# A change to a kernel

A Trainium2 kernel in raw Bass for eight cores. Each change is traced through the code before it is run; then its result is given, and at the end why.

## The inputs

From the reference program:

~~~python
D_MODEL = 1024
BATCH = 8
SEQ = 2048
DEPTH = 2
DEC_BATCH = 32
DEC_SEQ = 8
PAST_LEN = 8192
PAGE_SIZE = 128
N_A_LAYERS = DEPTH // 2
N_B_LAYERS = DEPTH - N_A_LAYERS
EPS = 1e-6
FFN_DIM = 2688
GLA_HEADS = 4
GLA_DK = D_MODEL // 2 // GLA_HEADS
GLA_DV = D_MODEL // GLA_HEADS
GLA_RANK = 16
GLA_TAU = 16.0
GLA_CHUNK = 64
GLA_QK = GLA_HEADS * GLA_DK
GLA_V = GLA_HEADS * GLA_DV
GLA_IN = 2 * GLA_QK + GLA_V + GLA_RANK + GLA_V
HEAD_DIM = 64
N_KV_HEADS = 4
HEADS_PER_GROUP = 4
DIL_GROUPS = ((128, 1), (512, 4), (2048, 16))
N_GROUPS = len(DIL_GROUPS)
N_Q_HEADS = N_GROUPS * HEADS_PER_GROUP
MAX_WINDOW = max(w for w, _ in DIL_GROUPS)
Q_BLOCK = 128
ROPE_THETA = 10000.0
kernel_name = 'yoco_gla_dilated_window_decoder_step'
def setup_inputs(seed: int = 0) -> dict:
    key = jax.random.key(seed)
    ks = jax.random.split(key, 19)
    def nrm(k, shape, scale):
        return jax.random.normal(k, shape, jnp.float32) * scale
    win_len = min(MAX_WINDOW, PAST_LEN)
    return {
        'x_prompt': nrm(ks[0], (BATCH, SEQ, D_MODEL), 1.0),
        'x_sample': nrm(ks[1], (DEC_BATCH, DEC_SEQ, D_MODEL), 1.0),
        'state_gla': nrm(ks[2], (N_A_LAYERS, DEC_BATCH, GLA_HEADS, GLA_DK, GLA_DV), 0.5),
        'cache_k_win': nrm(ks[3], (DEC_BATCH, win_len, N_KV_HEADS, HEAD_DIM), 1.0),
        'cache_v_win': nrm(ks[4], (DEC_BATCH, win_len, N_KV_HEADS, HEAD_DIM), 1.0),
        'norm_gains': 1.0 + nrm(ks[5], (DEPTH, 3, D_MODEL), 0.05),
        'ffn_w_in': nrm(ks[6], (DEPTH, 2, D_MODEL, 2 * FFN_DIM), D_MODEL ** -0.5),
        'ffn_w_out': nrm(ks[7], (DEPTH, 2, FFN_DIM, D_MODEL), FFN_DIM ** -0.5),
        'gla_w_in': nrm(ks[8], (N_A_LAYERS, D_MODEL, GLA_IN), D_MODEL ** -0.5),
        'gla_w_gate2': nrm(ks[9], (N_A_LAYERS, GLA_RANK, GLA_QK), GLA_RANK ** -0.5),
        'gla_b_gate': 2.0 + nrm(ks[10], (N_A_LAYERS, GLA_QK), 0.5),
        'gla_out_norm': 1.0 + nrm(ks[11], (N_A_LAYERS, GLA_DV), 0.05),
        'gla_w_out': nrm(ks[12], (N_A_LAYERS, GLA_V, D_MODEL), GLA_V ** -0.5),
        'kv_norm': 1.0 + nrm(ks[13], (D_MODEL,), 0.05),
        'kv_w': nrm(ks[14], (D_MODEL, 2 * N_KV_HEADS * HEAD_DIM), D_MODEL ** -0.5),
        'k_norm': 1.0 + nrm(ks[15], (HEAD_DIM,), 0.05),
        'attn_w_q': nrm(ks[16], (N_B_LAYERS, D_MODEL, N_Q_HEADS * HEAD_DIM), D_MODEL ** -0.5),
        'q_norm': 1.0 + nrm(ks[17], (N_B_LAYERS, HEAD_DIM), 0.05),
        'attn_w_out': nrm(ks[18], (N_B_LAYERS, N_Q_HEADS * HEAD_DIM, D_MODEL), (N_Q_HEADS * HEAD_DIM) ** -0.5),
    }
~~~

## The kernel

This version passes the check below. Parts that the changes do not touch are left out, as marked.

~~~python
import numpy as np
import concourse.bass as bass
import concourse.mybir as mybir
from concourse.bass_utils import run_bass_kernel_spmd
F32 = mybir.dt.float32
BF16 = mybir.dt.bfloat16
I32 = mybir.dt.int32
AF = mybir.ActivationFunctionType
ALU = mybir.AluOpType
AX = mybir.AxisListType
ENGS = ("pe", "act", "dve", "pool", "sp")
BCAP = {"f": 4, "n": 1, "m": 5}
EPS = 1e-6
SP, PL, ACT, DVE, PE = "sp", "pool", "act", "dve", "pe"
def sl_(start, n, step=1):
    return slice(start, start + (n - 1) * step + 1, step)
class Buf:
    def __init__(self, lo, hi, before):
        self.lo, self.hi, self.before = lo, hi, before
        self.keys = set()
class View:
    def __init__(self, bank, ap, steps=()):
        self.bank, self.ap, self.steps = bank, ap, tuple(steps)
# ... lines 24 to 28 left out
    def rearrange(self, spec, **k):
        return self.then(lambda a: a.rearrange(spec, **k))
# ... lines 31 to 36 left out
class Sched:
# ... lines 38 to 49 left out
        self.ps = []
    def buf(self, lo, hi):
        before = set()
# ... lines 53 to 61 left out
    def bank(self, cls):
        self.bclass.append(cls)
        self.btouch.append([])
        self.nbank += 1
        return self.nbank - 1
# ... lines 67 to 70 left out
    def op(self, eng, fn, reads=(), writes=(), dur=0.1, dma=None, nbytes=0):
        reads, writes = list(reads), list(writes)
        for r in list(reads):
            if r[0] == "ps":
                reads.remove(r)
                writes.append(r)
        i = len(self.ops)
        for k in set(writes):
            if k[0] == "ps":
                self.btouch[k[1]].append(i)
        deps = set()
        for k in reads + writes:
            if isinstance(k[0], Buf) and k not in k[0].keys:
                k[0].keys.add(k)
                deps |= k[0].before
        for r in reads:
            if r in self.lastw:
                deps.add(self.lastw[r])
        for w in writes:
            if w in self.lastw:
                deps.add(self.lastw[w])
            deps.update(self.readers.get(w, ()))
        deps.discard(i)
        self.ops.append((eng, fn, deps, dur, dma, nbytes, self.rank))
        for r in reads:
            self.readers.setdefault(r, []).append(i)
        for w in writes:
            self.lastw[w] = i
            self.readers[w] = []
        return i
# ... lines 101 to 117 left out
        last = [()] * n
# ... lines 119 to 122 left out
        nb = len(self.ps)
# ... lines 124 to 162 left out
        for _ in range(n):
# ... lines 164 to 205 left out
    def emit(self):
# ... lines 207 to 240 left out
        while remaining:
            moved = False
            for e in ENGS:
                while nexti[e] < len(seq[e]):
# ... lines 245 to 267 left out
                    prog[e].append((sorted(waits.items()), fn, (semobj[s], inc)))
# ... lines 269 to 272 left out
        fin = [(s, v) for s, v in total.items() if s != self.sem[SP].name]
        prog[SP].append((fin, None, None))
        with nc.Block() as block:
            def mk(ename):
                def body(e):
                    for waits, fn, inc in prog[ename]:
                        for s, v in waits:
                            e.wait_ge(semobj[s], v)
                        if fn is not None:
                            ins = fn(e)
                            ins.then_inc(inc[0], inc[1])
# ... lines 284 to 289 left out
B_ID, B_LE, B_GE, B_ONE, B_RM, B_SM, B_MN, B_MS, B_HI, B_END = 0, 128, 256, 384, 512, 640, 736, 832, 864, 866
F_SCP, F_SCS, F_SQ, F_END = 0, 256, 288, 292
# ... lines 292 to 326 left out
def build_rope():
    half = 32
# ... lines 329 to 332 left out
KA, KB_ = 11, 10
NWF, NWM = 4, 3
MIXB = 63872
QSC = float(128 ** -0.5)
MAGIC = 1597463007
def build():
    nc = bass.Bass("TRN2", target_bir_lowering=False)
    def din(name, shape):
# ... lines 341 to 347 stand in the diff
    wfi = din("wfi", [4, 21, 128, 2048]); wfo0 = din("wfo0", [4, 8, 128, KA * 128]); wfo1 = din("wfo1", [4, 8, 128, KB_ * 128])
    wglr = din("wglr", [128, 128]); wgqk = din("wgqk", [4, 128, 2048]); wgv = din("wgv", [4, 128, 2048]); wgr = din("wgr", [4, 128, 2048])
    gla_g2 = din("gla_w_gate2", [16, 512]); wgo = din("wgo", [4, 128, 2048])
    wkv = din("wkv", [2, 128, 2048]); wq = din("wq", [3, 128, 2048]); wo = din("wo", [4, 128, 1536])
    cbd = din("cb", [128, B_END]); cfd = din("cf", [128, F_END]); rope = din("rope", [128, 2, 2080])
    y_p = dout("y_p", [128, 8, 2048]); y_s = dout("y_s", [128, 8, 32])
    stp_o = dout("stp", [4, 128, 256]); sts_o = dout("sts", [4, 128, 4, 256])
# ... lines 355 to 361 stand in the diff
    wF = A("wF", [128, NWF, 2048], BF16)
    wM = A("wM", [128, NWM, 2048], BF16)
    CB = A("CB", [128, B_END], BF16)
    CF = A("CF", [128, F_END], F32)
    G = A("G", [128, 64], F32)
    Gx = A("Gx", [128, 8], F32)
    wg2 = A("wg2", [16, 512], BF16)
# ... lines 369 to 375 left out
    S.ps = [nc.alloc_psum_tensor(f"ps{b}", [128, 512], F32)[:, :] for b in range(8)]
    ctr = {"sm": 0, "sf": 0, "wf": 0, "wm": 0, "th": 0}
    bank, PSV, R = S.bank, S.view, S.real
    class Mix:
        def __init__(self, off=0):
            self.off = off
        def take(self, shape, dt):
            n = int(np.prod(shape[1:]))
            w = n if dt == F32 else (n + 1) // 2
            lo, hi = self.off, self.off + w
# ... lines 386 to 395 left out
    def mmt(n, k=1):
        return k * (max(n * 0.4167, 22) + 3) / 1e3
    def mm(out, pairs, reads, writes, start=True):
        def fn(e):
            ins = None
            for i, (l, r) in enumerate(pairs):
                ins = e.matmul(R(out), lhsT=l, rhs=r, start=(start and i == 0), stop=(i == len(pairs) - 1))
            return ins
        n = int(np.prod(out.shape[1:]))
        S.op(PE, fn, reads, writes, dur=mmt(n, len(pairs)))
    def mml(items, reads, writes, dur):
        def fn(e):
            ins = None
            for (o, l, r, st) in items:
                ins = e.matmul(R(o), lhsT=l, rhs=r, start=st, stop=True, skip_group_check=True)
            return ins
        S.op(PE, fn, reads, writes, dur=dur)
    def fsz(ap):
        return int(np.prod(ap.shape[1:]))
    def a_act(out, in_, func, reads, writes, scale=1.0, bias=0.0):
        S.op(ACT, lambda e: e.activation(out=out, in_=R(in_), func=func, scale=scale, bias=bias), reads, writes,
             dur=0.19 + fsz(out) * 0.834e-3)
    def a_copy(out, in_, reads, writes):
        S.op(ACT, lambda e: e.copy(out=out, in_=R(in_)), reads, writes, dur=0.19 + fsz(out) * 0.834e-3)
    def v_tt(out, a, b, op, reads, writes, dur=None):
        S.op(DVE, lambda e: e.tensor_tensor(out=out, in0=R(a), in1=R(b), op=op), reads, writes, dur=dur or 0.08 + fsz(out) * 1.042e-3)
    def v_stt(out, a, s, b, o0, o1, reads, writes):
        S.op(DVE, lambda e: e.scalar_tensor_tensor(out=out, in0=R(a), scalar=s, in1=R(b), op0=o0, op1=o1), reads, writes,
             dur=0.08 + fsz(out) * 1.042e-3)
    def v_ts(out, a, s1, s2, o0, o1, reads, writes):
        if s2 is None:
            S.op(DVE, lambda e: e.tensor_scalar(out=out, in0=R(a), scalar1=s1, scalar2=None, op0=o0), reads, writes, dur=0.08 + fsz(out) * 1.042e-3)
        else:
            S.op(DVE, lambda e: e.tensor_scalar(out=out, in0=R(a), scalar1=s1, scalar2=s2, op0=o0, op1=o1), reads, writes, dur=0.08 + fsz(out) * 1.042e-3)
    def v_copy(out, in_, reads, writes):
        S.op(DVE, lambda e: e.tensor_copy(out=out, in_=R(in_)), reads, writes, dur=0.08 + fsz(out) * 1.042e-3)
    def dma(eng, out, in_, reads, writes, sem, nbytes):
        S.op(eng, lambda e: e.dma_start(out=out, in_=in_), reads, writes, dur=(1.0 if eng == PL else 0.08), dma=sem, nbytes=nbytes)
    MUL, ADD, SUB = ALU.mult, ALU.add, ALU.subtract
# ... lines 435 to 442 stand in the diff
        t = wF if ring == "wf" else wM
        sl = ctr[ring] % nsl
        ctr[ring] += 1
        dma(PL, t[:, sl, 0:width], src, early, [K(ring, sl)], f"{ring}{sl}", 128 * width * 4)
        return t[:, sl, :], K(ring, sl)
# ... lines 448 to 471 stand in the diff
        ctr[r] += 1
        k = K("sm", j)
        t = [sm[0:rows, j, q * 8:q * 8 + ncol] for q in range(5)]
        m, y, a, i0, i1 = t
        hi, lo = smb[0:rows, j, 0:ncol], smb[0:rows, j, 8:8 + ncol]
        v_ts(m, ps_in, scale, EPS, MUL, ADD, [K("ps", bkey)], [k])
        v_ts(i0.bitcast(I32), m.bitcast(I32), 1, None, ALU.logical_shift_right, None, [], [k])
        v_ts(y.bitcast(I32), i0.bitcast(I32), -1.0, float(MAGIC), MUL, ADD, [], [k])
        for _ in range(3):
            v_tt(a, y, y, MUL, [], [k])
            v_stt(a, a, -0.5, m, MUL, MUL, [], [k])
            v_stt(y, a, 1.5, y, ADD, MUL, [], [k])
        v_copy(hi, y, [], [k])
        v_tt(lo, y, hi, SUB, [], [k])
        return hi, lo, k
    def spread(b, hi, lo, k, n, nh=1):
        rows = min(n, 128)
        w = 128 // nh
        items = []
        for tt in range((n + 127) // 128):
            for q, src in enumerate((hi, lo)):
                for h in range(nh):
# ... lines 494 to 513 stand in the diff
        S.rank = -1
        for (c0, n) in subs:
# ... lines 516 to 534 stand in the diff
                    a_act(tv, pg, AF.Tanh, [K("ps", bg)], [tk], scale=0.5)
                    v_stt(tv, tv, 1.0, pg, ADD, MUL, [K("ps", bg)], [tk])
                    v_tt(act[:, jj, c0:c0 + n], tv, pu, MUL, [tk, K("ps", bu)], [K("act", jj, c0)])
            for m in range(8):
                wv, wk = load_w("wf", wout[li, m], nj * 128)
                v = w8(wv, nj, 128)
                for (c0, n) in subs:
                    b = bank("f")
# ... lines 543 to 552 stand in the diff
            ctxs = []
            for (c0, n) in group:
                smp = n == 32
                ntt, ntok = max(1, n // 128), min(128, n)
                X = dict(c0=c0, n=n, smp=smp, ntt=ntt, ntok=ntok, hT=M.take([128, 8, n], BF16), uT=M.take([128, 8, n], BF16),
                         glr=M.take([16, n], BF16), A=M.take([128, 2, n], F32), B=M.take([128, 2, n], F32), hb=[])
                one = [M.take([128, n], BF16), M.take([128, ntt, ntok], BF16)]
                for _ in range(2):
                    X["hb"].append(dict(q=M.take([128, n], BF16), k=M.take([128, n], BF16), kd=one[0],
                                        kt=M.take([128, ntt, 128], BF16), v=M.take([128, ntt, 256], BF16), a=one[1]))
# ... lines 563 to 569 left out
                ctxs.append(X)
            for X in ctxs:
                b = bank("m")
                norm(p, X["c0"], X["n"], 8, X["hT"][0], K(X["hT"][1]), sqM, "sqM", b)
            wv, wk = load_w("wm", wglr[:, :], 128)
            w = w8(wv, 8, 16)
# ... lines 576 to 596 stand in the diff
                for mm_ in range(2):
                    m = m2 * 2 + mm_
                    for X in ctxs:
                        c0, n = X["c0"], X["n"]
                        uT, uB = X["uT"]
# ... lines 602 to 608 stand in the diff
        n, (glr, glB), (Aa, AB), (Bb, BB) = X["n"], X["glr"], X["A"], X["B"]
        for q in range(2):
            b = bank("m")
            mm(PSV(b)[:, 0:n], [(wg2[0:16, (h + q) * 128:(h + q + 1) * 128], glr[0:16, :])], [K(glB), K("wg2")], [K("ps", b)])
            a_act(Aa[:, q, :], PSV(b)[:, 0:n], AF.Exp, [K("ps", b), K("Gx")], [K(AB, q)], scale=-1.0, bias=Gx[:, h + q:h + q + 1])
        ab, bb = [K(AB, 0), K(AB, 1)], [K(BB, 0), K(BB, 1)]
# ... lines 615 to 622 left out
    def gla_qk(X, h, w, wk):
        n, ntt, ntok = X["n"], X["ntt"], X["ntok"]
        hTm, hB = X["hT"]
        hh = h % 2
        EQ, EK = X["A"][0][:, hh, :], X["B"][0][:, hh, :]
        kEQ, kEK = K(X["A"][1], hh), K(X["B"][1], hh)
        H = X["hb"][hh]
# ... lines 630 to 638 stand in the diff
        bt = bank("m")
        pv = PSV(bt)[:, :].bitcast(BF16)[:, 0:512].rearrange("p (a d) -> p a d", a=4)
        def ft(e):
            ins = None
            for tt in range(ntt):
                ins = e.transpose(out=R(pv[0:ntok, tt, :]), in_=kd[:, tt * 128:tt * 128 + ntok], identity=identb)
            return ins
        S.op(PE, ft, [K(kdB), K("CB")], [K("ps", bt)], dur=mmt(128, ntt) + 0.1)
        a_copy(kt_[0:ntok, :, :], pv[0:ntok, 0:ntt, :], [K("ps", bt)], [K(ktB)])
    def gla_core(X, h, w, wk, Sst, SstB):
        n, ntt, ntok, smp = X["n"], X["ntt"], X["ntok"], X["smp"]
        hTm, hB = X["hT"]
        hh = h % 2
        EQ, kEQ = X["A"][0][:, hh, :], K(X["A"][1], hh)
        H = X["hb"][hh]
        (qT, qB), (kT, kB), (kt_, ktB), (vv, vB), (Am, AmB) = H["q"], H["k"], H["kt"], H["v"], H["a"]
        (Sb, SbB), (oT, oB), (sqo, sqB) = X["Sb"], X["o"], X["sqo"]
        for t2 in range(0, ntt, 2):
            bv = bank("m")
# ... lines 658 to 664 stand in the diff
            pa = PSV(ba)[:, :].rearrange("p (a t) -> p a t", a=4)
            mml([(pa[:, tt, :], kT[:, tt * 128:(tt + 1) * 128], qT[:, tt * 128:(tt + 1) * 128], True) for tt in range(4)],
                [K(kB), K(qB)], [K("ps", ba)], mmt(128, 4))
            v_tt(Am[:, :, :], pa, CB[:, B_LE:B_LE + 128].unsqueeze(1).to_broadcast([128, 4, 128]), MUL, [K("ps", ba), K("CB")], [K(AmB)])
            bks = [bank("m"), bank("m")]
            a_copy(Sb[:, 0, :], Sst[:, h, :], [K(SstB, h)], [K(SbB, 0)])
            for q in range(2):
                mml([(PSV(bks[q])[:, z * 256:(z + 1) * 256], kt_[:, q * 2 + z, :], vv[:, q * 2 + z, :], True) for z in range(2)],
                    [K(ktB), K(vB)], [K("ps", bks[q])], mmt(256, 2))
                for z in range(2):
                    tt = q * 2 + z
# ... lines 676 to 690 left out
        else:
# ... lines 692 to 717 left out
            a_copy(oT[:, :, :], pv2, [K("ps", bo)], [K(oB, 0), K(oB, 1)])
            a_act(sqo[:, :, :], pv2, AF.Square, [K("ps", bo)], [K(sqB, 0), K(sqB, 1)])
        bs = bank("m")
        items = []
        for tt in range(ntt):
# ... lines 723 to 729 stand in the diff
    def gla_gate_out(X, h, w, wk):
        n = X["n"]
        hTm, hB = X["hT"]
# ... lines 733 to 739 stand in the diff
    def fm_norm_rope(bp, n, gcol, tab, tabk, F, write):
        (sq, sqB_), (qn, qnB), (t1, t1B), (t2, t2B) = F
        raw = PSV(bp)[:, 0:n]
        pk = K("ps", bp)
        a_act(sq[:, 0:n], raw, AF.Square, [pk], [K(sqB_)])
        S.op(ACT, lambda e: e.activation(out=qn[:, 0:n], in_=R(raw), func=AF.Copy, scale=G[:, gcol:gcol + 1]), [pk, K("G")], [K(qnB)], dur=0.28 + n * 0.834e-3)
        v_stt(t1[:, 0:n], raw, G[:, gcol:gcol + 1], tab[:, 0, 0:n], MUL, MUL, [pk, K("G"), tabk], [K(t1B)])
        bs = bank("m")
        rows = min(n, 128)
        ntt = (n + 127) // 128
# ... lines 750 to 753 left out
        hi, lo, ks_ = rsqrt_small(PSV(bs)[0:rows, 0:2 * ntt], bs, rows, 2 * ntt, 1.0 / 64)
# ... lines 755 to 763 left out
    def kvproj(p, subs):
        M = Mix(L1["off"])
        hTm, hB = M.take([128, 8, 512], BF16)
# ... lines 767 to 770 left out
        wk_, kk_ = load_w("wm", wkv[0], 2048)
        wv_, kv_ = load_w("wm", wkv[1], 2048)
        wK, wV = w8(wk_, 8, 256), w8(wv_, 8, 256)
        KT, KTs, Vsn = L1["KT"], L1["KTs"], L1["Vsn"]
        ci = 0
        for (c0, n) in subs:
# ... lines 777 to 779 left out
            dma(SP, tab[:, :, 0:n], rope[:, :, tc:tc + n], [], [K(tabB)], "ktab", 1024 * n)
            for t2 in range(0, max(1, n // 128), 2):
                bv = bank("m")
                nt = 2 if n == 512 else 1
                rows = min(n, 128)
# ... lines 785 to 791 stand in the diff
                    r0 = p * 1024 + c0 + t2 * 128
                    dma(SP, vp_o[r0:r0 + 256, :].rearrange("(a p) d -> p a d", p=128), v_[:, :, :], [K(vB_)], [K("vd", r0 // 256)], f"vf{ci % 2}", 262144)
                else:
                    dma(SP, vs_o[:, :], v_[0:32, 0, :], [K(vB_)], [], f"vf{ci % 2}", 32768)
                    v_copy(Vsn[0][0:32, :], PSV(bv)[0:32, 0:256], [K("ps", bv)], [K(Vsn[1])])
# ... lines 797 to 803 stand in the diff
                    if c0 < 1024:
                        q0 = p * 1024 + c0
                        a_copy(KT[0][:, kc, q0:q0 + n], kf[:, 0:n], [K(kfB)], [K(KT[1], q0 // 512, kc)])
                        dma(SP, kp_o[:, kc, q0:q0 + n], kf[:, 0:n], [K(kfB)], [], f"ko{kc}", 512 * n)
                    else:
                        a_copy(KTs[0][:, kc, :], kf[:, 0:n], [K(kfB)], [K(KTs[1], kc)])
                        dma(SP, ks_o[:, kc, :], kf[:, 0:n], [K(kfB)], [], f"ko{kc}", 512 * n)
                fm_norm_rope(b, n, 62, tab, K(tabB), Fb[0], write)
    def attn_chunk(p, cc, first=False, extra=()):
        c = 2 * p + cc
        c0, n = cc * 512, 512
        KT, KTB = L1["KT"]
        V2, V2B = L1["V2"]
        M = Mix(L1["off"])
        QT, QB = M.take([128, 6, 512], BF16)
# ... lines 819 to 821 left out
        hTm, hB = M.take([128, 8, 512], BF16)
# ... lines 823 to 835 left out
        for q3 in range(3):
            wts.append(load_w("wm", wq[q3], 2048))
        b = bank("m")
        norm(p, c0, n, 32, hTm, K(hB), sqM, "sqM", b)
        tc = tabcol(p, c0)
        dma(SP, tab[:, :, 0:n], rope[:, :, tc:tc + n], [], [K(tabB)], "qtab", 1024 * n)
        for ch in range(6):
# ... lines 843 to 849 stand in the diff
            if first:
                sample_q(ch, w, wk)
        M = Mix(off2)
        assert M.off + 20480 // 4 <= L1["smp"]
        On, OB = M.take([128, 6, 512], F32)
        Z, ZB = M.take([128, 2, 512], F32)
        Pe = [M.take([128, 2, 4, 128], BF16) for _ in range(2)]
# ... lines 857 to 862 stand in the diff
            pe_i[0] += 1
            bS = [bank("m"), bank("m")]
            for hp in range(2):
                pv = PSV(bS[hp])[:, :].rearrange("p (b h t) -> p b h t", b=2, h=2)
                items = []
            items = []
            for bi, ksl in enumerate(kbs):
                for jh in range(2):
                    for hp in range(2):
                        pv = PSV(bS[hp])[:, :].rearrange("p (b h t) -> p b h t", b=2, h=2)
                        items.append((pv[:, bi, jh, :], KT[hp * 64:hp * 64 + 64, jh, ksl], QT[hp * 64:hp * 64 + 64, 2 * g + jh, qsl], True))
            mml(items, qk + kall, [K("ps", bS[0]), K("ps", bS[1])], mmt(128, len(items) // 2) + 0.2)
# ... lines 875 to 880 stand in the diff
                v_tt(P[:, bi, :, :], P[:, bi, :, :], mask, MUL, [K("CB")], [K(PB, 0), K(PB, 1)], dur=0.33)
            ba = bank("m")
            pO = PSV(ba)[:, 0:256].rearrange("p (h t) -> p h t", h=2)
            pD = PSV(ba)[:, 256:512].rearrange("p (h t) -> p h t", h=2)
            items = []
            for bi in range(nb):
# ... lines 887 to 899 left out
        for b_ in range(4):
# ... lines 901 to 905 left out
            kbs.append(sl_(128 * Bk, 128))
            unit(0, sl_(128 * b_, 128), kbs, (lambda bi, j, b_=b_, off=off: V0[:, b_ + bi + off, j * 64:(j + 1) * 64]), [K(V0B)])
        for r in range(4):
            kbs, off = [], 1
            if c >= 1:
                kbs.append(sl_(512 * (c - 1) + r, 128, 4))
# ... lines 912 to 919 stand in the diff
            bS = [bank("m"), bank("m")]
            items = []
            for rr in range(4):
                r = r4 + rr
# ... lines 924 to 933 stand in the diff
            ba = bank("m")
            pO = PSV(ba)[:, 0:256].rearrange("p (h r t) -> p h r t", h=2, r=4)
            pD = PSV(ba)[:, 256:512].rearrange("p (h r t) -> p h r t", h=2, r=4)
            items = []
            for rr in range(4):
                r = r4 + rr
# ... lines 940 to 954 stand in the diff
        for g in range(3):
            v_tt(QT[:, 2 * g:2 * g + 2, :], On[:, 2 * g:2 * g + 2, :], Z[:, :, :], MUL, [K(OB, g), K(ZB)], [K(QB, 2 * g), K(QB, 2 * g + 1)])
        attn_out(p, [(c0, n, QT, qk)] + [(1024, 32, L1["S"]["QS"][0], [K(L1["S"]["QS"][1])]) for _ in extra])
    def attn_out(p, items):
        for m2 in range(4):
            wv, wk = load_w("wm", wo[m2], 1536)
            w = w8(wv, 6, 256)
            for mm_ in range(2):
                m = m2 * 2 + mm_
# ... lines 964 to 970 stand in the diff
        X = {}
        for name, shape, dt in (("QS", [128, 6, 32], BF16), ("Kc", [128, 2, 13 * 128], BF16), ("Ps", [128, 2, 192], BF16), ("Pn", [32, 2, 192], BF16),
                                ("Os", [128, 2, 96], F32), ("Ds", [128, 2, 96], F32), ("Zs", [128, 2, 32], F32), ("hT", [128, 8, 32], BF16),
                                ("F0", [128, 32], BF16), ("F1", [128, 32], BF16), ("F2", [128, 32], F32), ("F3", [128, 32], F32), ("tab", [128, 2, 32], F32)):
            X[name] = M.take(shape, dt)
        L1["S"] = X
        hTm, hB = X["hT"]
        tab, tabB = X["tab"]
        b = bank("m")
        norm(0, 1024, 32, 32, hTm, K(hB), sqM, "sqM", b)
        dma(SP, tab[:, :, :], rope[:, :, 2048:2080], [], [K(tabB)], "stab", 32768)
    def sample_q(ch, w, wk):
        X = L1["S"]
        hTm, hB = X["hT"]
# ... lines 985 to 991 stand in the diff
    def attn_sample():
        KTs, KTsB = L1["KTs"]
        Vsn, VsnB = L1["Vsn"]
        X = L1["S"]
        (QS, QSB), (Kc, KcB), (Ps, PsB), (Pn, PnB) = X["QS"], X["Kc"], X["Ps"], X["Pn"]
# ... lines 997 to 999 left out
        items = []
        for jh in range(2):
# ... lines 1002 to 1004 left out
        for hp in range(2):
# ... lines 1006 to 1008 left out
        for s_ in range(4):
            dma(PL, Kc[:, :, :], ckt[s_], [], [K(KcB, z) for z in range(3)], "kc", 1703936)
            bS = [bank("m"), bank("m")]
# ... lines 1012 to 1022 left out
        for hp in range(2):
# ... lines 1024 to 1058 left out
        for jh in range(2):
            v_tt(QS[:, jh:6:2, :], Os[:, jh, :].rearrange("p (g q) -> p g q", g=3),
                 Zs[:, jh, :].unsqueeze(1).to_broadcast([128, 3, 32]), MUL, [K(OsB), K(ZsB)], [K(QSB)])
    rk = [0]
    def stage(fn, *a, **k):
        S.rank = rk[0]
# ... lines 1065 to 1076 stand in the diff
    stage(gla, 0, [[(0, 512), (1024, 32)], [(512, 512)]], Sst, SstB)
    stage(ffn, 1, 0, 0, C2)
    stage(gla, 1, [[(0, 512)], [(512, 512)]], Sst, SstB)
    stage(ffn, 0, 0, 1, C3)
    M1 = Mix(0)
    L1["KT"] = M1.take([128, 2, 2048], BF16)
# ... lines 1083 to 1092 left out
    stage(attn_chunk, 0, 0, first=True)
# ... lines 1094 to 1097 left out
    stage(attn_chunk, 1, 1, extra=(1,))
    stage(ffn, 0, 1, 1, C2, last=True)
    stage(ffn, 1, 1, 1, C3, last=True)
# ... lines 1101 to 1105 left out
def make_in_maps(inp, ncores=8):
# ... lines 1107 to 1112 left out
    wfi = f(w_in.transpose(0, 4, 2, 1, 3, 5)).reshape(4, 21, 128, 2048)
# ... lines 1114 to 1118 left out
    q_, k_, v_, l_, r_ = gk[:, :, 0:512], gk[:, :, 512:1024], gk[:, :, 1024:2048], gk[:, :, 2048:2064], gk[:, :, 2064:3088]
    wgqk = np.stack([np.concatenate([q_[:, :, h * 128:(h + 1) * 128], k_[:, :, h * 128:(h + 1) * 128]], axis=2).reshape(128, 2048) for h in range(4)])
    wgv = np.stack([v_[:, :, h * 256:(h + 1) * 256].reshape(128, 2048) for h in range(4)])
    wgr = np.stack([r_[:, :, h * 256:(h + 1) * 256].reshape(128, 2048) for h in range(4)])
# ... lines 1123 to 1130 left out
    cb, cf = build_consts()
    shared = {
        "gains": f(small.T), "wfi": wfi, "wfo0": wfo0, "wfo1": wfo1,
        "wglr": f(l_).reshape(128, 128), "wgqk": f(wgqk), "wgv": f(wgv), "wgr": f(wgr), "wgo": f(wgo),
        "gla_w_gate2": f(inp["gla_w_gate2"])[0], "wkv": f(wkv), "wq": f(wq), "wo": f(wo),
        "cb": cb, "cf": cf, "rope": build_rope(),
    }
    m = np.arange(128)
    rows = np.concatenate([1920 + m] + [1536 + 4 * m + z for z in range(4)] + [16 * m + z for z in range(8)])
    fm = lambda a, n: f(f(a).reshape(n, 8, 128).transpose(2, 1, 0))
# ... lines 1141 to 1147 stand in the diff
        d["ckt"] = f(ck.transpose(0, 3, 2, 1)).reshape(4, 128, 2, 13 * 128)
        d["cv"] = f(inp["cache_v_win"][4 * i:4 * i + 4]).reshape(4, 2048, 256)
        maps.append(d)
    return maps
def assemble(results, ncores=8):
    tok = lambda a: a.transpose(2, 1, 0).reshape(a.shape[2], -1)
# ... lines 1154 to 1169 left out
~~~

## The check

Each version is built for the chip and then run in the instruction-level simulator with its race detector on. The run must end, and the outputs must be finite and agree with the reference within bounds. A version can fail by a data race, a semaphore race, a deadlock, NaN or inf, wrong values, a read of memory that it has not written, or a refusal by the build. The simulator fills memory that was never written with NaN and refuses most reads of bytes that still belong to an earlier tile.

## Change 1, to the kernel above

~~~diff
--- before.py
+++ after.py
@@ -341,7 +341,7 @@
         return nc.dram_tensor(name, list(shape), F32, kind="ExternalInput").ap()
     def dout(name, shape):
         return nc.dram_tensor(name, list(shape), F32, kind="ExternalOutput").ap()
-    xp = din("xp", [8, 128, 8, 256]); xs = din("xs", [128, 8, 32])
+    xp = din("xp", [4, 128, 8, 512]); xs = din("xs", [128, 8, 32])
     st_in = din("st", [4, 128, 4, 256])
     ckt = din("ckt", [4, 128, 2, 13 * 128]); cv = din("cv", [4, 2048, 256])
     gains = din("gains", [128, 64])
@@ -355,7 +355,7 @@
     kp_o = dout("kp", [128, 2, 2048]); vp_o = dout("vp", [2048, 256]); ks_o = dout("ks", [128, 2, 32]); vs_o = dout("vs", [32, 256])
     S = Sched(nc)
     A = nc.alloc_sbuf_tensor
-    xT = [A("xT0", [128, 8, 1024], F32), A("xT1", [128, 8, 1024], F32)]
+    xT = [A("xT0", [128, 2, 8, 512], F32), A("xT1", [128, 2, 8, 512], F32)]
     xS = A("xS", [128, 8, 32], F32)
     hT = A("hT", [128, 8, 1056], BF16)
     act = A("act", [128, KA, 1056], BF16)
@@ -435,8 +435,8 @@
     K = lambda *a: tuple(a)
     def load_w(ring, src, width):
         early = []
-        if ring == "wf" and 1 <= ctr["wf"] < NWF:
-            early = xk(0, 512, None, 0) if ctr["wf"] > 1 else xk(0, 0)
+        if ring == "wf" and ctr["wf"] < NWF:
+            early = (xk(0, 0, [2]), xk(0, 0, [7]), xk(0, 512, [3]), xk(0, 512, [7]))[ctr["wf"]]
         elif ring == "wm" and ctr["wm"] < NWM:
             early = [K("act", 4, 0)]
         nsl = NWF if ring == "wf" else NWM
@@ -448,24 +448,24 @@
     def w8(v, kt, ncol):
         return v[:, 0:kt * ncol].rearrange("p (kt c) -> p kt c", kt=kt)
     def xv(p, c0, n):
-        return xT[p][:, :, c0:c0 + n] if c0 < 1024 else xS[:, :, 0:n]
-    def xk(p, c0, fc=None, o=None):
+        return xT[p][:, c0 // 512, :, :] if c0 < 1024 else xS[:, :, 0:n]
+    def xk(p, c0, fc=None):
         p = p if c0 < 1024 else 2
-        return [K("x", p, c0, f, z) for f in (range(8) if fc is None else [fc]) for z in ((0, 256) if o is None else [o])]
+        return [K("x", p, c0, f) for f in (range(8) if fc is None else fc)]
     dma(PL, CB[:], cbd[:, :], [], [K("CB")], "cb", 128 * B_END * 4)
     dma(SP, G[:], gains[:, :], [], [K("G")], "g", 32768)
-    dma(SP, CF[:], cfd[:, :], [], [K("CF")], "cf", 128 * F_END * 4)
-    dma(PL, wg2[:], gla_g2[:, :], [], [K("wg2")], "wg2", 32768)
     v_ts(Gx[:, 0:4], G[:, 56:60], -1.0, None, MUL, None, [K("G")], [K("Gx")])
     v_ts(Gx[:, 4:6], G[:, 60:62], 0.5, None, MUL, None, [K("G")], [K("Gx")])
     identb = CB[:, B_ID:B_ID + 128]
     one1 = CB[:, B_ONE:B_ONE + 1]
-    def load_x(p, c0, n, after=()):
+    def load_x(p, c0, n, pieces, after=()):
         if n == 32:
             dma(SP, xS[:, :, :], xs[:, :, :], list(after), xk(p, c0), "xs", 131072)
             return
-        for o in (0, 256):
-            dma(SP, xT[p][:, :, c0 + o:c0 + o + 256], xp[(p * 1024 + c0 + o) // 256], list(after), xk(p, c0, None, o), f"x{p}_{c0}_{o}", 1048576)
+        w = 8 // pieces
+        for z in range(pieces):
+            dma(SP, xT[p][:, c0 // 512, z * w:z * w + w, :], xp[p * 2 + c0 // 512, :, z * w:z * w + w, :], list(after), xk(p, c0, range(z * w, z * w + w)),
+                f"x{p}_{c0}_{z}", 262144 * w)
     def rsqrt_small(ps_in, bkey, rows, ncol, scale):
         r = "sf" if S.bclass[bkey] == "n" else "sm"
         j = ctr[r] % 2 if r == "sf" else 2 + ctr[r] % (NSM - 2)
@@ -494,20 +494,24 @@
                     items.append((PSV(b)[h * w:h * w + w, tt * 128:tt * 128 + rows], src[:, tt * nh + h:tt * nh + h + 1].to_broadcast([rows, w]),
                                   identb[0:rows, 0:rows], q == 0))
         mml(items, [k, K("CB")], [K("ps", b)], mmt(rows, len(items) // nh) + (0.2 if nh > 1 else 0))
+    def hks(b):
+        return [K(b, z) for z in range(8)]
     def norm(p, c0, n, gcol, dst, dkey, sq, sqk, b):
         x = xv(p, c0, n)
         rows = min(128, n)
         nc_ = (n + 127) // 128
-        for tt in range(nc_):
-            a_act(sq[:, :, 0:rows], x[:, :, tt * 128:tt * 128 + rows], AF.Square, xk(p, c0, None, tt // 2 * 256), [K(sqk)])
-            mml([(PSV(b)[0:rows, tt:tt + 1], sq[:, fc, 0:rows], one1, tt == 0 and fc == 0) for fc in range(8)],
-                [K(sqk), K("CB")], [K("ps", b)], mmt(1, 8))
+        w = 2 if n == 512 else 8
+        for f0 in range(0, 8, w):
+            sv = sq.rearrange("p a b -> p (a b)")[:, 0:w * n].rearrange("p (a b) -> p a b", a=w)
+            a_act(sv, x[:, f0:f0 + w, :], AF.Square, xk(p, c0, range(f0, f0 + w)), [K(sqk)])
+            mml([(PSV(b)[0:rows, tt:tt + 1], sv[:, z, tt * 128:tt * 128 + rows], one1, f0 == 0 and z == 0 and tt == 0) for z in range(w) for tt in range(nc_)],
+                [K(sqk), K("CB")], [K("ps", b)], mmt(1, w * nc_))
         hi, lo, k = rsqrt_small(PSV(b)[0:rows, 0:nc_], b, rows, nc_, 1.0 / 1024)
         spread(b, hi, lo, k, n)
         for fc in range(8):
             v_stt(dst[:, fc, 0:n], x[:, fc, :], G[:, gcol + fc:gcol + fc + 1], PSV(b)[:, 0:n], MUL, MUL,
-                  xk(p, c0, fc) + [K("G"), K("ps", b)], [dkey])
-    def ffn(p, l, f, subs, last=False):
+                  xk(p, c0, [fc]) + [K("G"), K("ps", b)], [dkey + (fc,)])
+    def ffn(p, l, f, subs, last=False, lead=0):
         li = l * 2 + f
         gcol = (l * 3 + (0 if f == 0 else 2)) * 8
         rank = S.rank
@@ -516,19 +520,38 @@
             norm(p, c0, n, gcol, hT[:, :, c0:c0 + n], K("hT", c0), sqF, "sqF", bank("n"))
         S.rank = rank
         for part, (j0, nj, wout) in enumerate(((0, KA, wfo0), (KA, KB_, wfo1))):
+            pre = {}
+            if lead and part == 0:
+                c0, n = subs[0]
+                ws = [load_w("wf", wfi[li, j], 2048) for j in range(lead)]
+                bs_ = [bank("f") for _ in range(2 * lead)]
+                for kt in range(8):
+                    def fn(e, kt=kt):
+                        ins = None
+                        for q, b_ in enumerate(bs_):
+                            ins = e.matmul(R(PSV(b_)[:, 0:n]), lhsT=w8(ws[q // 2][0], 8, 256)[:, kt, (q % 2) * 128:(q % 2) * 128 + 128],
+                                           rhs=hT[:, kt, c0:c0 + n], start=(kt == 0), stop=(kt == 7), skip_group_check=True)
+                        return ins
+                    S.op(PE, fn, [w_[1] for w_ in ws] + [K("hT", c0, kt)], [K("ps", b_) for b_ in bs_], dur=mmt(n, 2 * lead))
+                for j in range(lead):
+                    pre[j] = (ws[j], bs_[2 * j], bs_[2 * j + 1])
             for jj in range(nj):
-                wv, wk = load_w("wf", wfi[li, j0 + jj], 2048)
+                wv, wk = pre[jj][0] if jj in pre else load_w("wf", wfi[li, j0 + jj], 2048)
                 v = w8(wv, 8, 256)
                 for (c0, n) in subs:
-                    hk = K("hT", c0)
-                    if n == 512:
+                    hk = [K("hT", c0, z) for z in range(8)]
+                    if jj in pre and c0 == 0:
+                        bg, bu = pre[jj][1:]
+                        pg, pu = PSV(bg)[:, 0:n], PSV(bu)[:, 0:n]
+                    elif n == 512:
                         bg, bu = bank("f"), bank("f")
                         pg, pu = PSV(bg)[:, 0:n], PSV(bu)[:, 0:n]
                     else:
                         bg = bu = bank("f")
                         pg, pu = PSV(bg)[:, 0:n], PSV(bg)[:, 64:64 + n]
-                    mm(pg, [(v[:, kt, 0:128], hT[:, kt, c0:c0 + n]) for kt in range(8)], [wk, hk], [K("ps", bg)])
-                    mm(pu, [(v[:, kt, 128:256], hT[:, kt, c0:c0 + n]) for kt in range(8)], [wk, hk], [K("ps", bu)])
+                    if not (jj in pre and c0 == 0):
+                        mm(pg, [(v[:, kt, 0:128], hT[:, kt, c0:c0 + n]) for kt in range(8)], [wk] + hk, [K("ps", bg)])
+                        mm(pu, [(v[:, kt, 128:256], hT[:, kt, c0:c0 + n]) for kt in range(8)], [wk] + hk, [K("ps", bu)])
                     s = ctr["th"] % 2
                     ctr["th"] += 1
                     tv, tk = th[:, s, 0:n], K("th", s)
@@ -543,10 +566,10 @@
                     mm(PSV(b)[:, 0:n], [(v[:, kt, :], act[:, kt, c0:c0 + n]) for kt in range(nj)],
                        [wk] + [K("act", kt, c0) for kt in range(nj)], [K("ps", b)])
                     v_stt(xv(p, c0, n)[:, m, :], PSV(b)[:, 0:n], 0.25, xv(p, c0, n)[:, m, :], MUL, ADD,
-                          [K("ps", b)], xk(p, c0, m))
+                          [K("ps", b)], xk(p, c0, [m]))
                     if last and part == 1:
                         dst = y_p[:, m, p * 1024 + c0:p * 1024 + c0 + n] if c0 < 1024 else y_s[:, m, :]
-                        dma(SP, dst, xv(p, c0, n)[:, m, :], xk(p, c0, m), [], f"y{m % 4}_{c0}_{p}", 512 * n)
+                        dma(SP, dst, xv(p, c0, n)[:, m, :], xk(p, c0, [m]), [], f"y{m % 4}_{c0}_{p}", 512 * n)
     def gla(p, groups, Sst, SstB):
         for group in groups:
             M = Mix(1024)
@@ -576,21 +599,27 @@
             for X in ctxs:
                 n = X["n"]
                 b = bank("m")
-                mm(PSV(b)[0:16, 0:n], [(w[:, kt, :], X["hT"][0][:, kt, :]) for kt in range(8)], [wk, K(X["hT"][1])], [K("ps", b)])
+                mm(PSV(b)[0:16, 0:n], [(w[:, kt, :], X["hT"][0][:, kt, :]) for kt in range(8)], [wk] + hks(X["hT"][1]), [K("ps", b)])
                 a_copy(X["glr"][0], PSV(b)[0:16, 0:n], [K("ps", b)], [K(X["glr"][1])])
-            for h in range(4):
+            def lead_in(h):
                 if h % 2 == 0:
                     for X in ctxs:
                         gla_gates(X, h)
-                wq_, kq_ = load_w("wm", wgqk[h], 2048)
+                w_, k_ = load_w("wm", wgqk[h], 2048)
                 for X in ctxs:
-                    gla_qk(X, h, w8(wq_, 8, 256), kq_)
-                wv_, kv_ = load_w("wm", wgv[h], 2048)
+                    gla_qk(X, h, w8(w_, 8, 256), k_)
+            lead_in(0)
+            for h in range(4):
+                w_, k_ = load_w("wm", wgv[h], 2048)
                 for X in ctxs:
-                    gla_core(X, h, w8(wv_, 8, 256), kv_, Sst, SstB)
-                wr_, kr_ = load_w("wm", wgr[h], 2048)
+                    gla_core(X, h, w8(w_, 8, 256), k_, Sst, SstB)
+                if h < 3:
+                    lead_in(h + 1)
                 for X in ctxs:
-                    gla_gate_out(X, h, w8(wr_, 8, 256), kr_)
+                    gla_scale(X)
+                w_, k_ = load_w("wm", wgr[h], 2048)
+                for X in ctxs:
+                    gla_gate_out(X, h, w8(w_, 8, 256), k_)
             for m2 in range(4):
                 wv, wk = load_w("wm", wgo[m2], 2048)
                 w = w8(wv, 8, 256)
@@ -602,7 +631,7 @@
                         b = bank("m")
                         mm(PSV(b)[:, 0:n], [(w[:, kt, mm_ * 128:(mm_ + 1) * 128], uT[:, kt, :]) for kt in range(8)],
                            [wk] + [K(uB, z) for z in range(4)], [K("ps", b)])
-                        v_tt(xv(p, c0, n)[:, m, :], xv(p, c0, n)[:, m, :], PSV(b)[:, 0:n], ADD, [K("ps", b)], xk(p, c0, m))
+                        v_tt(xv(p, c0, n)[:, m, :], xv(p, c0, n)[:, m, :], PSV(b)[:, 0:n], ADD, [K("ps", b)], xk(p, c0, [m]))
         if p == 1:
             dma(SP, stp_o.rearrange("h p d -> p h d"), Sst[:, :, :], [K(SstB, h) for h in range(4)], [], "stp", 524288)
     def gla_gates(X, h):
@@ -630,9 +659,9 @@
         (qT, qB), (kT, kB), (kd, kdB), (kt_, ktB) = H["q"], H["k"], H["kd"], H["kt"]
         segw = 8 if X["smp"] else 128
         bq, bk = bank("m"), bank("m")
-        mm(PSV(bq)[:, 0:n], [(w[:, kt, 0:128], hTm[:, kt, :]) for kt in range(8)], [wk, K(hB)], [K("ps", bq)])
+        mm(PSV(bq)[:, 0:n], [(w[:, kt, 0:128], hTm[:, kt, :]) for kt in range(8)], [wk] + hks(hB), [K("ps", bq)])
         v_stt(qT, PSV(bq)[:, 0:n], QSC, EQ, MUL, MUL, [K("ps", bq), kEQ], [K(qB)])
-        mm(PSV(bk)[:, 0:n], [(w[:, kt, 128:256], hTm[:, kt, :]) for kt in range(8)], [wk, K(hB)], [K("ps", bk)])
+        mm(PSV(bk)[:, 0:n], [(w[:, kt, 128:256], hTm[:, kt, :]) for kt in range(8)], [wk] + hks(hB), [K("ps", bk)])
         v_tt(kT, PSV(bk)[:, 0:n], EK, MUL, [K("ps", bk), kEK], [K(kB)])
         v_tt(kd.rearrange("p (s w) -> p s w", w=segw), kT.rearrange("p (s w) -> p s w", w=segw),
              EQ[:, segw - 1:n:segw].unsqueeze(2).to_broadcast([128, n // segw, segw]), MUL, [K(kB), kEQ], [K(kdB)])
@@ -658,7 +687,7 @@
             nt = min(2, ntt - t2)
             for tt in range(t2, t2 + nt):
                 mm(PSV(bv)[0:ntok, (tt - t2) * 256:(tt - t2 + 1) * 256], [(hTm[:, kt, tt * 128:tt * 128 + ntok], w[:, kt, :]) for kt in range(8)],
-                   [wk, K(hB)], [K("ps", bv)])
+                   [wk] + hks(hB), [K("ps", bv)])
             a_copy(vv[0:ntok, t2:t2 + nt, :], PSV(bv)[0:ntok, 0:nt * 256].rearrange("p (a d) -> p a d", a=nt), [K("ps", bv)], [K(vB)])
         ba = bank("m")
         if not smp:
@@ -723,7 +752,10 @@
             for half in range(2):
                 items.append((PSV(bs)[0:ntok, tt:tt + 1], sqo[:, half, tt * 128:tt * 128 + ntok], one1, tt == 0 and half == 0))
         mml(items, [K(sqB, 0), K(sqB, 1), K("CB")], [K("ps", bs)], mmt(1, len(items)))
-        hi, lo, ks_ = rsqrt_small(PSV(bs)[0:ntok, 0:ntt], bs, ntok, ntt, 1.0 / 256)
+        X["rs"] = (bs, rsqrt_small(PSV(bs)[0:ntok, 0:ntt], bs, ntok, ntt, 1.0 / 256))
+    def gla_scale(X):
+        n, (oT, oB) = X["n"], X["o"]
+        bs, (hi, lo, ks_) = X["rs"]
         spread(bs, hi, lo, ks_, n)
         for half in range(2):
             v_stt(oT[:, half, :], oT[:, half, :], Gx[:, 4 + half:5 + half], PSV(bs)[:, 0:n], MUL, MUL, [K("ps", bs), K("Gx")], [K(oB, half)])
@@ -733,7 +765,7 @@
         (oT, oB), (tr, trB), (uT, uB) = X["o"], X["tr"], X["uT"]
         for half in range(2):
             br = bank("m")
-            mm(PSV(br)[:, 0:n], [(w[:, kt, half * 128:(half + 1) * 128], hTm[:, kt, :]) for kt in range(8)], [wk, K(hB)], [K("ps", br)])
+            mm(PSV(br)[:, 0:n], [(w[:, kt, half * 128:(half + 1) * 128], hTm[:, kt, :]) for kt in range(8)], [wk] + hks(hB), [K("ps", br)])
             a_act(tr, PSV(br)[:, 0:n], AF.Tanh, [K("ps", br)], [K(trB)], scale=0.5)
             v_stt(tr, tr, 1.0, PSV(br)[:, 0:n], ADD, MUL, [K("ps", br)], [K(trB)])
             v_tt(uT[:, h * 2 + half, :], oT[:, half, :], tr, MUL, [K(oB, half), K(trB)], [K(uB, h)])
@@ -785,7 +817,7 @@
                 for z in range(nt):
                     tt = t2 + z
                     mm(PSV(bv)[0:rows, z * 256:(z + 1) * 256], [(hTm[:, kt, tt * 128:tt * 128 + rows], wV[:, kt, :]) for kt in range(8)],
-                       [kv_, K(hB)], [K("ps", bv)])
+                       [kv_] + hks(hB), [K("ps", bv)])
                 v_, vB_ = vf[ci % 2]
                 a_copy(v_[0:rows, 0:nt, :], PSV(bv)[0:rows, 0:nt * 256].rearrange("p (a d) -> p a d", a=nt), [K("ps", bv)], [K(vB_)])
                 if n == 512:
@@ -797,7 +829,7 @@
                 ci += 1
             for kc in range(2):
                 b = bank("m")
-                mm(PSV(b)[:, 0:n], [(wK[:, kt, kc * 128:(kc + 1) * 128], hTm[:, kt, 0:n]) for kt in range(8)], [kk_, K(hB)], [K("ps", b)])
+                mm(PSV(b)[:, 0:n], [(wK[:, kt, kc * 128:(kc + 1) * 128], hTm[:, kt, 0:n]) for kt in range(8)], [kk_] + hks(hB), [K("ps", b)])
                 kf, kfB = kfm[kc]
                 def write(t_, r_, rk, kc=kc, c0=c0, n=n, kf=kf, kfB=kfB):
                     v_tt(kf[:, 0:n], t_, r_, MUL, rk, [K(kfB)])
@@ -843,7 +875,7 @@
             wv, wk = wts[ch // 2]
             w = w8(wv, 8, 256)
             b = bank("m")
-            mm(PSV(b)[:, 0:n], [(w[:, kt, (ch % 2) * 128:(ch % 2) * 128 + 128], hTm[:, kt, 0:n]) for kt in range(8)], [wk, K(hB)], [K("ps", b)])
+            mm(PSV(b)[:, 0:n], [(w[:, kt, (ch % 2) * 128:(ch % 2) * 128 + 128], hTm[:, kt, 0:n]) for kt in range(8)], [wk] + hks(hB), [K("ps", b)])
             def write(t_, r_, rk, ch=ch, n=n):
                 v_tt(QT[:, ch, :], t_, r_, MUL, rk, [K(QB, ch)])
             fm_norm_rope(b, n, 63, tab, K(tabB), Fb[ch % 2], write)
@@ -857,6 +889,7 @@
         pe_i = [0]
         qk = [K(QB, z) for z in range(6)]
         kall = [K(KTB, z, kc) for z in range(c + 1) for kc in range(2)]
+        units = []
         def unit(g, qsl, kbs, vts, vkeys):
             nb = len(kbs)
             P, PB = Pe[pe_i[0] % 2]
@@ -875,6 +908,10 @@
             for hp in range(2):
                 pv = PSV(bS[hp])[:, :].rearrange("p (b h t) -> p b h t", b=2, h=2)
                 a_act(P[:, 0:nb, hp:4:2, :], pv[:, 0:nb, :, :], AF.Exp, [K("ps", bS[hp])], [K(PB, hp)], scale=0.125)
+            units.append(lambda: values(g, qsl, nb, P, PB, vts, vkeys))
+            if len(units) > 1:
+                units.pop(0)()
+        def values(g, qsl, nb, P, PB, vts, vkeys):
             mk = [B_GE, B_LE] if nb == 2 else [B_LE]
             for bi in range(nb):
                 mask = CB[:, mk[bi]:mk[bi] + 128].unsqueeze(1).to_broadcast([128, 4, 128])
@@ -912,8 +949,8 @@
                 off = 0
             kbs.append(sl_(512 * c + r, 128, 4))
             unit(1, sl_(r, 128, 4), kbs, (lambda bi, j, r=r, off=off: V1[:, bi + off, r, j * 64:(j + 1) * 64]), [K(V1B)])
-        R = 32 * (c + 1)
-        for r4 in range(0, 16, 4):
+        nrow = 32 * (c + 1)
+        def unit2(r4):
             P, PB = Pe[pe_i[0] % 2]
             pe_i[0] += 1
             Pv = P.rearrange("p b j t -> p (b j t)")[:, 0:512].rearrange("p (q h r t) -> p q h r t", q=2, h=2, r=4)
@@ -924,10 +961,14 @@
                 for jh in range(2):
                     for hp in range(2):
                         pv = PSV(bS[hp])[:, 0:256].rearrange("p (h r t) -> p h r t", h=2, r=4)
-                        items.append((pv[0:R, jh, rr, :], KT[hp * 64:hp * 64 + 64, jh, sl_(r, R, 16)], QT[hp * 64:hp * 64 + 64, 4 + jh, sl_(r, 32, 16)], True))
+                        items.append((pv[0:nrow, jh, rr, :], KT[hp * 64:hp * 64 + 64, jh, sl_(r, nrow, 16)], QT[hp * 64:hp * 64 + 64, 4 + jh, sl_(r, 32, 16)], True))
             mml(items, qk + kall, [K("ps", bS[0]), K("ps", bS[1])], mmt(32, len(items)) + 0.2)
             for hp in range(2):
-                a_act(Pv[0:R, hp, :, :, :].rearrange("p h r t -> p (h r t)"), PSV(bS[hp])[0:R, 0:256], AF.Exp, [K("ps", bS[hp])], [K(PB, hp)], scale=0.125)
+                a_act(Pv[0:nrow, hp, :, :, :].rearrange("p h r t -> p (h r t)"), PSV(bS[hp])[0:nrow, 0:256], AF.Exp, [K("ps", bS[hp])], [K(PB, hp)], scale=0.125)
+            units.append(lambda: values2(r4, P, PB, Pv))
+            if len(units) > 1:
+                units.pop(0)()
+        def values2(r4, P, PB, Pv):
             pl = P.rearrange("p b j t -> p (b j t)")[32 * c:32 * c + 32, 0:512].rearrange("p (x t) -> p x t", t=32)
             mask = CB[32 * c:32 * c + 32, B_LE + 32 * c:B_LE + 32 * c + 32].unsqueeze(1).to_broadcast([32, 16, 32])
             v_tt(pl, pl, mask, MUL, [K("CB")], [K(PB, 0), K(PB, 1)], dur=0.33)
@@ -940,15 +981,18 @@
                 for jh in range(2):
                     for hp in range(2):
                         j = jh * 2 + hp
-                        items.append((pO[hp * 64:hp * 64 + 64, jh, rr, :], V2[0:R, r, j * 64:(j + 1) * 64], Pv[0:R, hp, jh, rr, :], rr == 0 and jh == 0))
+                        items.append((pO[hp * 64:hp * 64 + 64, jh, rr, :], V2[0:nrow, r, j * 64:(j + 1) * 64], Pv[0:nrow, hp, jh, rr, :], rr == 0 and jh == 0))
             for hp in range(2):
-                items.append((PSV(ba)[hp * 64:hp * 64 + 64, 256:512], CB[0:R, B_ONE:B_ONE + 64], Pv[0:R, hp, :, :, :].rearrange("p h r t -> p (h r t)"), False))
+                items.append((PSV(ba)[hp * 64:hp * 64 + 64, 256:512], CB[0:nrow, B_ONE:B_ONE + 64], Pv[0:nrow, hp, :, :, :].rearrange("p h r t -> p (h r t)"), False))
             mml(items, [K(PB, 0), K(PB, 1), K("CB")] + [K(V2B, z) for z in range(c + 1)], [K("ps", ba)], mmt(32, 16) + 0.3)
             for jh in range(2):
                 o_ = On[:, 4 + jh, :].rearrange("p (t r) -> p r t", r=16)[:, r4:r4 + 4, :]
                 z_ = Z[:, jh, :].rearrange("p (t r) -> p r t", r=16)[:, r4:r4 + 4, :]
                 a_copy(o_, pO[:, jh, :, :], [K("ps", ba)], [K(OB, 2)])
                 v_tt(z_, z_, pD[:, jh, :, :], ADD, [K("ps", ba)], [K(ZB)])
+        for r4 in range(0, 16, 4):
+            unit2(r4)
+        units.pop(0)()
         for q in range(4):
             cs = slice(q * 128, (q + 1) * 128)
             S.op(DVE, (lambda e, cs=cs: e.reciprocal(out=Z[:, :, cs], in_=Z[:, :, cs])), [], [K(ZB)] if q == 0 else [K(ZB)], dur=2.2)
@@ -964,7 +1008,7 @@
                 for (c0, n, q_, qk_) in items:
                     b = bank("m")
                     mm(PSV(b)[:, 0:n], [(w[:, kt, mm_ * 128:(mm_ + 1) * 128], q_[:, kt, :]) for kt in range(6)], [wk] + qk_, [K("ps", b)])
-                    v_tt(xv(p, c0, n)[:, m, :], xv(p, c0, n)[:, m, :], PSV(b)[:, 0:n], ADD, [K("ps", b)], xk(p, c0, m))
+                    v_tt(xv(p, c0, n)[:, m, :], xv(p, c0, n)[:, m, :], PSV(b)[:, 0:n], ADD, [K("ps", b)], xk(p, c0, [m]))
     STILES = [(0, 0, 0, 1, 8)] + [(1 + z, 1, z, 4, 2) for z in range(4)] + [(5 + z, 2, z, 1, 1) for z in range(8)]
     def sample_setup():
         M = Mix(L1["smp"])
@@ -985,7 +1029,7 @@
         tab, tabB = X["tab"]
         QS, QSB = X["QS"]
         b = bank("m")
-        mm(PSV(b)[:, 0:32], [(w[:, kt, (ch % 2) * 128:(ch % 2) * 128 + 128], hTm[:, kt, :]) for kt in range(8)], [wk, K(hB)], [K("ps", b)])
+        mm(PSV(b)[:, 0:32], [(w[:, kt, (ch % 2) * 128:(ch % 2) * 128 + 128], hTm[:, kt, :]) for kt in range(8)], [wk] + hks(hB), [K("ps", b)])
         def write(t_, r_, rk):
             v_tt(QS[:, ch, :], t_, r_, MUL, rk, [K(QSB)])
         fm_norm_rope(b, 32, 63, tab, K(tabB), [X["F%d" % z] for z in range(4)], write)
@@ -1065,12 +1109,14 @@
         rk[0] += 1
         fn(*a, **k)
     C2, C3 = [(0, 512), (512, 512)], [(0, 512), (512, 512), (1024, 32)]
-    stage(load_x, 0, 0, 512)
-    stage(load_x, 0, 512, 512)
-    load_x(0, 1024, 32)
-    stage(ffn, 0, 0, 0, C3)
-    load_x(1, 0, 512, [K("act", 3, 0)])
-    load_x(1, 512, 512, [K("act", 5, 0)])
+    stage(load_x, 0, 0, 512, 4)
+    stage(load_x, 0, 512, 512, 2, xk(0, 0, [5]))
+    load_x(0, 1024, 32, 1)
+    dma(SP, CF[:], cfd[:, :], xk(0, 512), [K("CF")], "cf", 128 * F_END * 4)
+    dma(PL, wg2[:], gla_g2[:, :], xk(0, 512), [K("wg2")], "wg2", 32768)
+    stage(ffn, 0, 0, 0, C3, lead=2)
+    load_x(1, 0, 512, 2, [K("act", 3, 0)])
+    load_x(1, 512, 512, 2, [K("act", 5, 0)])
     M0 = Mix(0)
     Sst, SstB = M0.take([128, 4, 256], F32)
     S.op(PL, lambda e: e.memset(Sst[:, :, :], 0.0), [], [K(SstB, h) for h in range(4)], dur=1.0)
@@ -1141,7 +1187,7 @@
     maps = []
     for i in range(ncores):
         d = dict(shared)
-        d["xp"] = f(f(inp["x_prompt"][i]).reshape(8, 256, 8, 128).transpose(0, 3, 2, 1))
+        d["xp"] = f(f(inp["x_prompt"][i]).reshape(4, 512, 8, 128).transpose(0, 3, 2, 1))
         d["xs"] = fm(inp["x_sample"][4 * i:4 * i + 4], 32)
         d["st"] = f(f(inp["state_gla"][0, 4 * i:4 * i + 4]).transpose(1, 2, 0, 3))
         ck = f(inp["cache_k_win"][4 * i:4 * i + 4]).reshape(4, 2048, 2, 128)[:, rows]
~~~

### Trace

1. The hunks, in diff order.
   - `xp` becomes [4,128,8,512]. `xT` becomes [128,2,8,512] fp32.
   - `load_w` gates the first four wf loads on x keys.
   - `xv`, `xk` and `load_x` go to pieces of fc. The CF and wg2 loads move later.
   - `norm` squares two fc at a time and writes keys `dkey + (fc,)`.
   - `ffn` gains `lead`: two weight slots, four "f" banks, and eight PE ops that interleave four accumulations.
   - `gla` is reordered through `lead_in`, `gla_scale` and `X["rs"]`. Readers of hT buffers use `hks`.
   - `attn_chunk` defers `values` and `values2` through `units`. The local `R` becomes `nrow`.
   - The startup stages and the host layout of `xp` change.

2. Layout of x. `xT[p]` holds 2*8*512 = 8192 fp32 per partition, as 8*1024 did, so there is no growth. The host reshape (4,512,8,128) with transpose (0,3,2,1) gives [4,128,8,512]. Prompt half p and chunk c0 read `xp[p * 2 + c0 // 512]`: (0,0)→0, (0,512)→1, (1,512)→3. With four pieces w=2 and the bytes are 128*2*512*4 = 524288 = 262144*2. The xk range for z=3 is 6..7, and `xv` returns [128,8,512]. This closes.

3. Norm. For n=512, w=2, so `sv` takes 1024 elements of `sq`. The old code wrote [:, :, 0:rows], which is 8*128 = 1024, so it fits. For n=32, w=8 and 256 elements are used. The start flag is true only at f0=0, z=0, tt=0. The Trainium skill (PSUM) states that this clears the bits of the whole bank in the written quadrants, so columns 1 to 3 overwrite on their first visit and then add. Each matmul follows its Square through `K(sqk)`. The sums are right.

4. Keys. `K("hT", c0)` plus `(fc,)` gives ("hT", c0, fc), which `hk` in `ffn` lists with z in 0..7. `K(hB)` plus `(fc,)` equals an entry of `hks(hB)`. The printed readers are all changed. Lines 563 to 569, 767 to 770 and 823 to 835 are left out and not judged.

5. Is the lead block bound to the right chunk? At recording, `c0, n = subs[0]` gives c0=0, n=512. For C3, `ws` holds wf slots 0 and 1, and `bs_` holds four banks. Each kt records this function:
   `def fn(e, kt=kt):` with `R(PSV(b_)[:, 0:n])` and `rhs=hT[:, kt, c0:c0 + n]`.
   Only kt is a default argument. `ws`, `bs_`, `c0` and `n` are free variables of `ffn`.

6. When does `fn` run? `S.op` stores it: `self.ops.append((eng, fn, deps, ...))`. The call is in `emit`, inside the block body: `ins = fn(e)`. That is after all stages have been recorded, since the physical bank behind `PSV(b_)` is also resolved then through `R`.

7. What do c0 and n hold at that time? The same `ffn` scope runs `for (c0, n) in subs:` for each jj and again for each m, in both parts. These are ordinary for statements, not comprehensions, so they rebind the same cells. The last trip for subs C3 is (1024, 32), and `ffn` returns with c0=1024, n=32. `ws` and `bs_` are assigned once, so they stay right. The helpers `mm` and `mml` are unaffected because their closures hold their own arguments.

8. The instructions emitted for kt=0: four matmuls write [:, 0:32] of the four lead banks, with rhs `hT[:, 0, 1024:1056]`. kt=7 does the same with hT row 7. No emitted lead matmul writes columns 32 to 511.

9. Who writes the operand before that read? The recorded dependency is `K("hT", c0, kt)`, evaluated while c0 was 0, so PE waits for the DVE write of hT[:, kt, 0:512] only. The bytes 1024:1056 are written by `norm` of the third sub under ("hT", 1024, fc). Its Square shares `K(sqk)` with the Squares of chunk 512, so it follows the arrival of that x chunk, whose DMA waits for `xk(0, 0, [5])`. No dependency puts it ahead of the lead matmuls. hT is otherwise unwritten in this first stage, so the first lead matmul can read never-written bytes.

10. Does the fault need a particular schedule? No. The consumer of the pre banks has eager arguments: `pg, pu = PSV(bg)[:, 0:n], PSV(bu)[:, 0:n]` with n=512. Then `a_act(tv, pg, AF.Tanh, ...)` reads 512 columns and `v_tt(..., pu, ...)` reads 512 more. Columns 32 to 511 have no lead write. This is the first `ffn` stage: earlier bank use is by `norm` on class "n" only, while four "f" banks are live together for the lead. At least three of them cannot be that one n bank, so they were never written. The read of unwritten PSUM follows on every schedule.

11. Does the non-lead path repair it? `if not (jj in pre and c0 == 0):` skips the two `mm` calls for jj 0 and 1 at c0=0. Nothing fills columns 32 to 511 before Tanh.

12. Lead banks and slots otherwise. Four banks equal BCAP "f"=4, and the pair of jj=0 is released by its own ACT and DVE ops before c0=512 needs two. The `th` slots run 0, 1, 0, 1, and jj=1 at c0=0 depends only on jj=0 at c0=512. No cycle shows in the printed lines; the allocator's lines are left out.

13. GLA reorder. The wm ring has three slots: glr→0, qk0→1, gv0→2, qk1→0, gr0→1, gv1→2. Each overwrite is recorded after the last use of its slot. `lead_in(2)` rewrites A and B after core 1 is recorded, and WAR dependencies cover it. `X["rs"]` for head h is used by `gla_scale` before core h+1 replaces it. `oT` is read by `gla_gate_out` of h before core h+1 writes it. This closes.

14. Attention deferral. Unit k writes Pe[k%2], then pops the values of k-1 on Pe[(k-1)%2]. Unit k+1 reuses that buffer only after those reads are recorded. The lambdas capture parameters of each call of `unit` or `unit2`, so late binding does no harm there. The first `unit2(0)` pops the last `unit` values, r4=12 leaves one entry, and `units.pop(0)()` drains it before the reciprocal.

15. Ranking. The late-bound `c0` and `n` in the lead `fn` are decisive. The hT read is possible early. The read of PSUM columns 32 to 511 by Tanh is certain. The earliest consequence is a read of never-written memory, at the first lead matmul or at Tanh. The forecast is a failure by reading unwritten memory.

Verdict before the run: it reads memory that it has not written, or goes out of bounds (chance of passing: 3 in 100).

### Result

The version read memory that it had not written, or went out of bounds.

~~~text
RuntimeError: Attempt to read data for sbuf tensor hT (id: 9) accessed memory that's uninitialized
~~~

## Trying a fix

Steps 5 to 9 found this: the uninitialized read of `hT` comes from the lead `fn`, whose free `c0` and `n` are 1024 and 32 when `emit` calls it. A repair must fix both values at recording, as `kt=kt` already does; the printed deferred lambdas need no change.

~~~diff
--- before.py
+++ after.py
@@ -527,5 +527,5 @@
                 bs_ = [bank("f") for _ in range(2 * lead)]
                 for kt in range(8):
-                    def fn(e, kt=kt):
+                    def fn(e, kt=kt, c0=c0, n=n):
                         ins = None
                         for q, b_ in enumerate(bs_):
~~~

With `c0=0` and `n=512` bound, each lead matmul reads the row its key `K("hT", c0, kt)` orders and fills all 512 columns that Tanh reads. Dependencies, durations and banks are unchanged, so the schedule that already built stays. The remaining risk is a hidden later fault: the `sm` slots held longer until `gla_scale`, whose count `NSM` is left out, or left-out readers of the renamed keys. These weigh little. Chance of passing: 90 in 100.

The patched version passed the check.

The run confirms the cause: with `c0` and `n` bound at recording, the check passes, though the patched version was not run on a chip. The patch cures the fault. It adds no order and gives up no part of the change; the eight interleaved lead operations remain. The forecast's doubts about `NSM` and the renamed keys concern left-out lines and did not come true in this run. The other hunks passed only together.

## Why change 1 failed

The deciding rule is Python's closure binding, visible in the code: a free variable is looked up when the function is called, not when it is defined. Before the change these products went through `mm`, whose slices were built at recording and passed as arguments. A chip would be harmed too: the instructions themselves omit 480 columns per bank, so jj 0 and 1 of chunk 0 would be computed from stale PSUM. That was not run.

The trace in hindsight. Steps 5 to 9 decided it, and they hold. The result settles step 15's doubt about which symptom comes first: the hT operand read, before Tanh's PSUM read. The unwritten columns 32 to 511 share the cause, so the patched version has none. Step 3 took the capacity of `sq` from the old slice, as its allocation is left out. Steps 4 and 12 set aside left-out lines, among them the bank allocator's. Step 10 leans on those lines without saying so. `ffn` calls `bank("n")` once per sub and hands the bank to `norm`, and the printed code does not show that all three calls get the same physical bank, so its count of at least three never-written lead banks is not proved. Its conclusion holds even with three different banks, because one of the four lead banks then still had no earlier write.

To carry over. When a builder records closures and calls them later, check every name the closure reads from an enclosing function that rebinds it afterwards, and compare its value at call time with the one used for the recorded dependency keys.
